# A change to a kernel

A Trainium2 kernel in raw Bass for eight cores. Each change is traced through the code before it is run; then its result is given, and at the end why.

## The inputs

From the reference program:

~~~python
D_MODEL = 1024
BATCH = 8
SEQ = 2048
DEPTH = 1
DEC_BATCH = 128
DEC_SEQ = 8
EPS = 1e-5
W_MIX = D_MODEL
W_CONV = W_MIX // 2
W_SSM = W_MIX - W_CONV
CONV_W = 3
SSM_H = 16
N_GROUPS = W_SSM // SSM_H
STATE_P = 64
D_FF = ((8 * D_MODEL // 3 + 255) // 256) * 256
def setup_inputs(seed: int = 0) -> dict:
    key = jax.random.key(seed)
    ks = jax.random.split(key, 26)
    nrm = jax.random.normal
    lam_im_base = math.pi * jnp.arange(STATE_P, dtype=jnp.float32)
    return {
        'x_prompt': nrm(ks[0], (BATCH, SEQ, D_MODEL), jnp.float32),
        'x_sample': nrm(ks[1], (DEC_BATCH, DEC_SEQ, D_MODEL), jnp.float32),
        'cache_conv': nrm(ks[2], (DEPTH, DEC_BATCH, CONV_W - 1, W_CONV), jnp.float32),
        'state_ssm_re': 0.5 * nrm(ks[3], (DEPTH, DEC_BATCH, N_GROUPS, STATE_P), jnp.float32),
        'state_ssm_im': 0.5 * nrm(ks[4], (DEPTH, DEC_BATCH, N_GROUPS, STATE_P), jnp.float32),
        'norm_mix': 1.0 + 0.02 * nrm(ks[5], (DEPTH, D_MODEL), jnp.float32),
        'w_in': nrm(ks[6], (DEPTH, D_MODEL, 3 * W_CONV + W_SSM), jnp.float32) * D_MODEL ** -0.5,
        'conv_w': nrm(ks[7], (DEPTH, CONV_W, W_CONV), jnp.float32) * CONV_W ** -0.5,
        'ssm_lam_re': -0.5 + 0.01 * nrm(ks[8], (DEPTH, N_GROUPS, STATE_P), jnp.float32),
        'ssm_lam_im': lam_im_base + 0.01 * nrm(ks[9], (DEPTH, N_GROUPS, STATE_P), jnp.float32),
        'ssm_log_dt': jax.random.uniform(ks[10], (DEPTH, N_GROUPS), jnp.float32,
                                         minval=math.log(1e-3), maxval=math.log(1e-1)),
        'ssm_b_re': nrm(ks[11], (DEPTH, N_GROUPS, STATE_P, SSM_H), jnp.float32) * (2 * SSM_H) ** -0.5,
        'ssm_b_im': nrm(ks[12], (DEPTH, N_GROUPS, STATE_P, SSM_H), jnp.float32) * (2 * SSM_H) ** -0.5,
        'ssm_c_re': nrm(ks[13], (DEPTH, N_GROUPS, SSM_H, STATE_P), jnp.float32) * STATE_P ** -0.5,
        'ssm_c_im': nrm(ks[14], (DEPTH, N_GROUPS, SSM_H, STATE_P), jnp.float32) * STATE_P ** -0.5,
        'ssm_d': nrm(ks[15], (DEPTH, W_SSM), jnp.float32),
        'w_glu': nrm(ks[16], (DEPTH, W_SSM, W_SSM), jnp.float32) * W_SSM ** -0.5,
        'b_glu': 0.01 * nrm(ks[17], (DEPTH, W_SSM), jnp.float32),
        'w_out': nrm(ks[18], (DEPTH, W_MIX, D_MODEL), jnp.float32) * W_MIX ** -0.5,
        'norm_ffn': 1.0 + 0.02 * nrm(ks[19], (DEPTH, D_MODEL), jnp.float32),
        'w_gate': nrm(ks[20], (DEPTH, D_MODEL, D_FF), jnp.float32) * D_MODEL ** -0.5,
        'w_up': nrm(ks[21], (DEPTH, D_MODEL, D_FF), jnp.float32) * D_MODEL ** -0.5,
        'w_down': nrm(ks[22], (DEPTH, D_FF, D_MODEL), jnp.float32) * D_FF ** -0.5,
        'norm_final': 1.0 + 0.02 * nrm(ks[23], (D_MODEL,), jnp.float32),
    }
~~~

## The kernel

This version passes the check below. Parts that the changes do not touch are left out, as marked.

~~~python
import math
from contextlib import ExitStack
from itertools import cycle
import numpy as np
import concourse.bass as bass
import concourse.mybir as mybir
from concourse.bass_utils import run_bass_kernel_spmd
F32 = mybir.dt.float32
BF16 = mybir.dt.bfloat16
AF = mybir.ActivationFunctionType
ALU = mybir.AluOpType
MUL, ADD, SUB = ALU.mult, ALU.add, ALU.subtract
NCORES = 8
D = 1024
DFF = 2816
NF = 22
EPS = 1e-5
NPOS = 2176
NTILE = 17
NC_ = 272
NCP = 256
INV2PI = 1.0 / (2.0 * math.pi)
TWO_PI = 6.2831845
MAGIC = 12582912.0
O_LR, O_LI, O_LD = 0, 16, 32
O_I9, O_DREP = 48, 64
NPT = 128
O_BR, O_BI, O_CR, O_CI = 128, 384, 640, 896
NPB = 1152
A_BG, A_CW, A_M, A_EPS, A_HPI, A_IOTA = 0, 4, 16, 18, 19, 20
NPA = 276
CH5 = [(lo, min(lo + 436, NPOS)) for lo in range(0, NPOS, 436)]
W_ORDER = [12, 13, 14, 15, 8, 4, 9, 5, 0, 10, 6, 1, 11, 7, 2, 3]
NWI = 6
SLOT = {m: n % NWI for n, m in enumerate(W_ORDER)}
class Sig:
    def __init__(self, sem, at, known):
        self.sem = sem
        self.at = at
        self.known = known
        self.n = 0
    def up(self, key, by=1):
        self.n += by
        self.at[key] = self.n
        return by
    def __call__(self, key):
        return self.sem, self.at[key] if self.known else 1
class Banks:
    def __init__(self):
        self.holder = [None] * 8
        self.of = {}
    def turn(self, b, key, sig, by):
        was = self.holder[b]
        self.holder[b] = (sig, by)
        self.of[key] = b
        return [] if was is None else [was[0](was[1])]
def build_nc():
    counts = {}
    program(counts, False)
    return program(counts, True)
def program(counts, known):
    nc = bass.Bass("TRN2", target_bir_lowering=False)
    dt_in = lambda n, s: nc.dram_tensor(n, s, F32, kind="ExternalInput").ap()
    dt_out = lambda n, s: nc.dram_tensor(n, s, F32, kind="ExternalOutput").ap()
# ... lines 65 to 81 left out
    x1_s = nc.dram_tensor("x1_s", [NPOS, D], F32, kind="Internal").ap()
    with ExitStack() as st, nc.allow_non_contiguous_dma(reason="small param layouts"):
        base = (nc.sbuf_base + 63) // 64 * 64
        room = nc.sbuf_usable_end - base - 64
        st.enter_context(nc.sbuf_tensor("slab", [128, room // 4], F32))
        T = lambda name, off, shape, dt=F32: nc.alloc_sbuf_tensor_at(name, list(shape), dt, offset=base + off)
        PSUM = st.enter_context(nc.psum_tensor("PSUM", [128, 8, 512], F32))
        def sig(name):
            return Sig(st.enter_context(nc.semaphore("s_" + name)), counts.setdefault(name, {}), known)
        XT = T("XT", 0, [128, 8, NPOS], BF16)
        MIX = [T("MIX%d" % k, 34816 + k * 4352, [128, NPOS], BF16) for k in range(8)]
        UB = [T("UB%d" % j, 69632 + j * 4352, [128, NPOS], BF16) for j in range(4)]
        BLT = T("BLT", 87040, [128, 4, 8, 2, 128], BF16)
        WOUT = [T("WOUT%d" % k, o, [128, D], BF16) for k, o in enumerate(
            (133888, 135936, 137984, 140032, 162560 + 4 * 2048, 162560 + 5 * 2048, 162560 + 2 * 2048, 112128))]
        VX = [T("VX%d" % i, 103424 + i * 10880, [128, 10, NC_]) for i in range(2)]
        XR = [T("XR%d" % i, o, [128, D]) for i, o in enumerate((
# ... lines 99 to 101 left out
        XN = [T("XN%d" % i, o, [128, D], BF16) for i, o in enumerate((119808, 121856, 158944, 192384))]
        ZR = [T("Z%d" % i, 125184 + i * 4352, [128, 2, 4, NC_], BF16) for i in range(2)]
        IDF = T("IDF", 123904, [128, 2, 128])
        G1B = T("G1B", 125184, [128, D])
        BDR = T("BDR", 67584, [128, 16, 32])
        NBDI = T("NBDI", 61472 + 2048, [128, 16, 32])
        COS = [T("COS%d" % i, 133888 + i * 8192, [128, 4, NCP]) for i in range(2)]
        SIN = [T("SIN%d" % i, 133888 + i * 8192 + 4096, [128, 4, NCP]) for i in range(2)]
# ... lines 110 to 112 left out
        PARP = T("PARP", 152320, [128, NPB - NPT])
        WIN = [T("WIN%d" % i, 162560 + i * 2048, [128, 8, 128], BF16) for i in range(NWI)]
        WGLU = T("WGLU", 162560, [128, 4, 512], BF16)
        KT = T("KT", 174848, [128, 4, 8, 128], BF16)
        CH = T("CH", 183040, [128, 16, 8, 2, 32], BF16)
        CA = [T("CA0", 60928, [128, 8, NC_])] * 3 + [T("CA3", 103424, [128, 8, NC_])]
        ZN = T("ZN", 150272 + 8192, [128, 2, 16, 16])
        GT = [T("GT%d" % i, 125184 + i * 1024, [128, 436], BF16) for i in range(4)]
        G2B = T("G2B", 69632, [128, D])
        JNK0 = T("JNK0", 67584, [128, D], BF16)
        PB = [T("PB%d" % i, o, [128, 8, 16, 16]) for i, o in enumerate((133888, 142080, 87040, 95232))]
        TB = [T("TB%d" % i, o, [128, 4112], BF16) for i, o in enumerate((53248, 183040))]
        CLR = T("CLR", 34816, [128, 16, 9, 16])
        CLI = T("CLI", 34816 + 9216, [128, 16, 9, 16])
        CLP = T("CLP", 143104, [128, 16, 9, 16])
        q_off = [61472]
        m_off = [199424]
        def qt(name, n=256):
            t = T(name, q_off[0], [128, n])
            q_off[0] += n * 4
            return t
        def mt(name, shape, dt=F32):
            n = 2 if dt == BF16 else 4
            for s in shape[1:]:
                n *= s
            t = T(name, m_off[0], shape, dt)
            m_off[0] = (m_off[0] + n + 31) // 32 * 32
            return t
        bbr, bbi, qb, qd = (qt(n) for n in ("bbr", "bbi", "qb", "qd"))
        PART = mt("PART", [128, NPT])
        PARA = mt("PARA", [128, NPA])
        H0 = mt("H0", [128, 2, 16, 16])
        XC = [mt("XC%d" % i, [128, 436]) for i in range(2)]
        CCH = mt("CCH", [128, 4, 2, 16])
        OSC = mt("OSC", [128, 4, 2, 17])
        IDB = mt("IDB", [128, 128], BF16)
        IDH = [T("IDH%d" % i, 65568 + 256 * i, [128, 128], BF16) for i in range(2)]
        SS = [mt("SS%d" % i, [128, NTILE]) for i in range(3)]
        RS = [mt("RS%d" % i, [128, NTILE]) for i in range(3)]
        L9R = mt("L9R", [128, 16, 9])
        L9I = mt("L9I", [128, 16, 9])
        RR = mt("RR", [128, 16])
        F8 = mt("F8", [128, 16])
        ZPO = mt("ZPO", [128, 2, 16])
# ... lines 157 to 159 left out
        ACT_ = [T("ACT%d" % f, 34816 + f * 4352, [128, NPOS], BF16) for f in range(NF)]
        WD = [T("WD%d" % f, 130560 + f * 2048, [128, D], BF16) for f in range(NF)]
        WGU = [T("WGU%d" % i, 175616 + i * 4096, [128, 2, 8, 128], BF16) for i in range(3)]
        SIL = [T("SIL%d" % i, 187904 + i * 1792, [128, 436]) for i in range(2)]
        G3B = T("G3B", 191488, [128, D])
        X1R = [T("X1R%d" % i, i * 4096, [128, D]) for i in range(4)]
        YO = [T("YO%d" % i, 16384 + i * 4096, [128, D]) for i in range(3)]
        JNK = T("JNK", 28672, [128, D], BF16)
        LDX = [sig("ldx%d" % i) for i in range(10)]
# ... lines 169 to 171 left out
        LDW = [sig("ldw%d" % i) for i in range(NWI)]
        LDGLU, LDWO, LDWD = sig("ldglu"), sig("ldwo"), sig("ldwd")
        LDGU = [sig("ldgu%d" % i) for i in range(3)]
        STX = [sig("stx%d" % i) for i in range(8)]
        LDX1 = [sig("ldx1_%d" % i) for i in range(4)]
        STY = [sig("sty%d" % i) for i in range(3)]
        STO = sig("sto")
        TR, PJ, BTP, KTM, EP, ES, YP, GL, WO, GU, DN = (
            sig(n) for n in ("tr", "pj", "btp", "ktm", "ep", "es", "yp", "gl", "wo", "gu", "dn"))
        PA, SQ, RT, XTA, UBA, MKA, KTA, TBA, XCA, HAL, CAA, GEL, ZHA, SGA, SLA = (
            sig(n) for n in ("pa", "sq", "rt", "xta", "uba", "mka", "kta", "tba", "xca", "hal", "caa", "gel",
                             "zha", "sga", "sla"))
        PV, RCP, XNV, XTV, VXV, LV, TPV, MXV, ZNV, GTV, X1V, ACV, Y1V, YOV, KTV, TBV = (
            sig(n) for n in ("pv", "rcp", "xnv", "xtv", "vxv", "lv", "tpv", "mxv", "znv", "gtv", "x1v",
                             "acv", "y1v", "yov", "ktv", "tbv"))
        PP, CHP = (sig(n) for n in ("pp", "chp"))
        BK = Banks()
        pt_ = lambda o, n: PART[:, o:o + n]
        pp_ = lambda o, n: PARP[:, o - NPT:o - NPT + n]
        HPI = PARA[:, A_HPI:A_HPI + 1]
        IOTA = PARA[:, A_IOTA:A_IOTA + NCP]
        M_ = [PARA[:, A_M:A_M + 1], PARA[:, A_M + 1:A_M + 2]]
# ... lines 194 to 215 left out
        def tensor(e):
# ... lines 217 to 232 left out
            def xt_ready(ci, q):
                t = need_t(q) - 1
                e.wait_ge(*XTA((ci, t, 0)))
                e.wait_ge(*xt_sig(ci, t, 1)((ci, t, 1)))
                if t > 0:
                    e.wait_ge(*xt_sig(ci, t - 1, 1)((ci, t - 1, 1)))
            def proj(ring, m, q, by, key):
                lo, hi = CH5[q]
                i = SLOT[m]
                b = next(ring)
                if q == 0:
                    e.wait_ge(*LDW[i](m))
                for w in BK.turn(b, ("pj", m, q), by, key):
                    e.wait_ge(*w)
                for k in range(8):
                    mm = e.matmul(PSUM[:, b, 0:hi - lo], lhsT=WIN[i][:, k, :], rhs=XT[:, k, lo:hi],
                                  start=(k == 0), stop=(k == 7))
                mm.then_inc(PJ.sem, PJ.up((m, q)))
            def cx(j, q):
                proj(four, 8 + j, q, XCA, (j, q))
                proj(four, 4 + j, q, VXV, (j, q))
            def bm(j):
                e.wait_ge(*TPV((j, 0)))
                for q in range(5):
                    proj(four, j, q, MXV, (j, q))
# ... lines 258 to 272 left out
            def e_sample():
                for k in range(4):
                    for w in BK.turn(4 + k, ("es", k), ZNV, "last"):
                        e.wait_ge(*w)
                for j in range(4):
# ... lines 278 to 287 left out
            def b_table(j, ring):
                e.wait_ge(*PV("tb1"))
                e.wait_ge(*PP(("idh", 1)))
                for g in range(4):
# ... lines 292 to 294 left out
                    for n in range(4):
                        lo = ((2 * g + n // 2) * 16 + 4 * j) * 32
                        for e_ in range(2):
                            mm = e.matmul(PSUM[:, b, n * 128:(n + 1) * 128],
                                          lhsT=TB[n % 2][:, lo + 16 - 16 * e_:lo + 144 - 16 * e_], rhs=IDH[e_][:, :],
                                          start=(e_ == 0), stop=(e_ == 1))
                    mm.then_inc(BTP.sem, BTP.up((j, g)))
            def k_table():
                b = next(four)
                for w in BK.turn(b, "kt", KTA, "last"):
                    e.wait_ge(*w)
                e.wait_ge(*PP("nbd1"))
                e.wait_ge(*PV("cli"))
                for j in range(4):
                    for k in range(4):
                        pr = 4 * j + k
                        for lt, rt, last in ((BDR, CLR, 0), (NBDI, CLI, 1)):
                            mm = e.matmul(PSUM[32 * k:32 * k + 32, b, j * 128:(j + 1) * 128], lhsT=lt[:, pr, :],
                                          rhs=rt[:, pr, 0:8, :].rearrange("p s h -> p (s h)"), start=(last == 0),
                                          stop=(last == 1), tile_position=(0, 32 * k), skip_group_check=True)
                mm.then_inc(KTM.sem, KTM.up("kt"))
            def y_out(j, ring):
                z = ZR[j % 2]
                e.wait_ge(*LV(("p1", j, 1)))
                e.wait_ge(*ZHA(("h", j)))
                if j == 0:
                    e.wait_ge(*KTA("last"))
                    e.wait_ge(*CHP("last"))
                for s in range(8):
                    b = next(ring)
# ... lines 325 to 336 left out
            def glu(q):
                lo, hi = CH5[q]
                e.wait_ge(*GEL((3, (hi - 1) // NC_)))
                for m in range(4):
                    b = next(eight)
                    for w in BK.turn(b, ("gl", q, m), SGA, (q, m)):
                        e.wait_ge(*w)
                    for k in range(4):
                        mm = e.matmul(PSUM[:, b, 0:hi - lo], lhsT=WGLU[:, k, m * 128:(m + 1) * 128],
                                      rhs=MIX[4 + k][:, lo:hi], start=(k == 0), stop=(k == 3))
                    mm.then_inc(GL.sem, GL.up((q, m)))
            def w_out(t):
                e.wait_ge(*GTV((last_q(t), 3)))
                for half in range(2):
                    b = next(eight)
                    for w in BK.turn(b, ("wo", t, half), X1V, (t, half)):
                        e.wait_ge(*w)
                    for k in range(8):
                        mm = e.matmul(PSUM[:, b, :], lhsT=MIX[k][:, t * 128:(t + 1) * 128],
                                      rhs=WOUT[k][:, half * 512:(half + 1) * 512], start=(k == 0), stop=(k == 7))
                    mm.then_inc(WO.sem, WO.up((t, half)))
            def gate_up(f, q):
                lo, hi = CH5[q]
                if q == 0:
                    e.wait_ge(*LDGU[f % 3](f))
                if f == 0:
                    xt_ready(1, q)
                for gi, by in ((0, SLA), (1, ACV)):
                    b = next(eight)
                    for w in BK.turn(b, ("gu", f, q, gi), by, (f, q)):
                        e.wait_ge(*w)
                    for k in range(8):
                        mm = e.matmul(PSUM[:, b, 0:hi - lo], lhsT=WGU[f % 3][:, gi, k, :], rhs=XT[:, k, lo:hi],
                                      start=(k == 0), stop=(k == 7))
                    mm.then_inc(GU.sem, GU.up((f, q, gi)))
            def down(t):
                if t == 0:
                    e.wait_ge(*LDWD(NF - 1))
                if t == 0:
                    e.wait_ge(*ACV((NF - 1, 4)))
                for half in range(2):
                    b = next(eight)
                    for w in BK.turn(b, ("dn", t, half), Y1V, (t, half)):
                        e.wait_ge(*w)
                    for f in range(NF):
                        mm = e.matmul(PSUM[:, b, :], lhsT=ACT_[f][:, t * 128:(t + 1) * 128],
                                      rhs=WD[f][:, half * 512:(half + 1) * 512], start=(f == 0), stop=(f == NF - 1))
                    mm.then_inc(DN.sem, DN.up((t, half)))
            for q, ts in enumerate((range(5), range(5, 8), range(8, 12), range(12, 17), ())):
                for t in ts:
                    tr(0, t)
                xt_ready(0, q)
                for j in range(4):
                    proj(eight, 12 + j, q, ub_sig(j), (j, q))
            b_table(0, eight)
            e_prompt(0)
            k_table()
            for q in range(5):
                cx(0, q)
                if q < 3:
                    b_table(q + 1, four)
            for i in range(4):
                if i:
                    bm(i - 1)
                    y_out(i - 1, four)
                if i < 3:
                    for q in range(4):
                        cx(i + 1, q)
                    e_prompt(i + 1)
                    cx(i + 1, 4)
            bm(3)
            e_sample()
            y_out(3, four)
            e.wait_ge(*LDGLU(3))
            for q in range(5):
                glu(q)
            e.wait_ge(*LDWO(6))
            for t in range(NTILE):
                w_out(t)
                if t >= 3:
                    tr(1, t - 3)
            tr(1, 14)
            gate_up(0, 0)
            tr(1, 15)
            gate_up(0, 1)
            tr(1, 16)
            for q in range(2, 5):
                gate_up(0, q)
            for f in range(1, NF):
                for q in range(5):
                    gate_up(f, q)
            for t in range(NTILE):
                down(t)
        def scalar(e):
            def sq(ci, t, x, junk):
                e.activation(out=junk, in_=x, func=AF.Square, accum_out=SS[ci][:, t:t + 1]).then_inc(
                    SQ.sem, SQ.up((ci, t)))
            def rt(ci, t, n):
                e.wait_ge(*SQ((ci, t + n - 1)))
                e.activation(out=RS[ci][:, t:t + n], in_=SS[ci][:, t:t + n], func=AF.Sqrt, scale=1.0 / D,
                             bias=PARA[:, A_EPS:A_EPS + 1]).then_inc(RT.sem, RT.up((ci, t)))
            def sq0(t):
                e.wait_ge(*LDX[t % 10](("x", t)))
                if t:
                    e.wait_ge(*SQ((0, t - 1)))
                sq(0, t, XR[t % 10][:, :], JNK0[:, :])
            def xt(ci, t, hh):
                b = BK.of["tr", ci, t, hh]
                e.wait_ge(*TR((ci, t, hh)))
                e.copy(out=XT[:, hh * 4:hh * 4 + 4, t * 128:(t + 1) * 128],
                       in_=PSUM[:, b, :].rearrange("p (k c) -> p k c", k=4)).then_inc(XTA.sem, XTA.up((ci, t, hh)))
            def xts(ci, t):
                for hh in range(2):
                    if xt_sig(ci, t, hh) is XTA:
                        xt(ci, t, hh)
            def ub(j, q):
                lo, hi = CH5[q]
                b = BK.of["pj", 12 + j, q]
                e.wait_ge(*PJ((12 + j, q)))
                e.copy(out=UB[j][:, lo:hi], in_=PSUM[:, b, 0:hi - lo]).then_inc(UBA.sem, UBA.up((j, q)))
            def ubs(q):
                for j in range(4):
                    ub(j, q)
            def mask(j, g):
                b = BK.of["bt", j, g]
                e.wait_ge(*BTP((j, g)))
                if (j, g) == (0, 0):
                    e.wait_ge(*PV("tb1"))
                e.copy(out=BLT[:, j, 2 * g:2 * g + 2, :, :].rearrange("p q r s -> p (q r s)"),
                       in_=PSUM[:, b, :]).then_inc(MKA.sem, MKA.up((j, g)))
            def masks(j):
                for g in range(4):
                    mask(j, g)
            def angles(j):
                if j < 2:
                    e.wait_ge(*PV("cli" if j else "tb0"))
                if j >= 2:
                    e.wait_ge(*LV(("sm", j - 2, 1)))
                for k in range(4):
                    pr = 4 * j + k
                    e.activation(out=SIN[j % 2][:, k, :], in_=IOTA, func=AF.Copy, scale=F8[:, pr:pr + 1]).then_inc(
                        TBA.sem, TBA.up(("a", j, k)))
            def sines(j):
                c, s = t3(COS[j % 2]), t3(SIN[j % 2])
                e.wait_ge(*TBV(("t", j)))
                e.activation(out=c, in_=s, func=AF.Abs).then_inc(TBA.sem, TBA.up(("abs", j)))
                e.wait_ge(*TBA(("abs", j)))
                e.activation(out=c, in_=c, func=AF.Sin, scale=-TWO_PI, bias=HPI).then_inc(TBA.sem, TBA.up(("cos", j)))
                e.activation(out=s, in_=s, func=AF.Sin, scale=TWO_PI).then_inc(TBA.sem, TBA.up(("sin", j)))
            def xc(j, q):
                lo, hi = CH5[q]
                b = BK.of["pj", 8 + j, q]
                e.wait_ge(*PJ((8 + j, q)))
                if (j, q) > (0, 1):
                    e.wait_ge(*VXV((j, q - 2) if q >= 2 else (j - 1, q + 3)))
                e.copy(out=XC[(5 * j + q) % 2][:, 0:hi - lo], in_=PSUM[:, b, 0:hi - lo]).then_inc(
                    XCA.sem, XCA.up((j, q)))
            def halo(j):
                v = VX[j % 2]
                e.wait_ge(*VXV((j, 4)))
                e.copy(out=v[:, 0:2, 1:NCP], in_=v[:, 8:10, 0:NCP - 1]).then_inc(HAL.sem, HAL.up(("h", j)))
                e.mul(out=v[:, 0:2, 0:1], in_=PARA[:, 0:2].unsqueeze(2), mul=0.0).then_inc(HAL.sem, HAL.up(("z", j)))
                e.copy(out=v[:, 0:2, NCP:NC_], in_=CCH[:, j, :, :]).then_inc(HAL.sem, HAL.up(("c", j)))
                e.copy(out=OSC[:, j, :, :], in_=v[:, 8:10, NCP - 1:NC_]).then_inc(HAL.sem, HAL.up(("o", j)))
            def tap(j):
                if j == 0:
                    e.wait_ge(*PV("cli"))
                    e.wait_ge(*CHP("last"))
                elif j < 3:
                    e.wait_ge(*MXV((j - 1, 4)))
                else:
                    e.wait_ge(*TPV((2, 0)))
                    e.wait_ge(*HAL(("o", 2)))
                e.activation(out=caf[j], in_=flat(VX[j % 2])[:, 2 * NC_:], func=AF.Copy,
                             scale=PARA[:, A_CW + 3 * j + 2:A_CW + 3 * j + 3]).then_inc(CAA.sem, CAA.up(j))
            def z_const(i):
                e.mul(out=ZR[i][:, :, :, 0:1], in_=PARA[:, 0:8].rearrange("p (a b c) -> p a b c", a=2, b=4),
                      mul=0.0).then_inc(ZHA.sem, ZHA.up(("c", i)))
            def z_h0(j):
                if j >= 2:
                    e.wait_ge(*YP((j - 2, 7)))
                e.copy(out=ZR[j % 2][:, :, :, NCP:NC_], in_=H0[:, :, 4 * j:4 * j + 4, :]).then_inc(
                    ZHA.sem, ZHA.up(("h", j)))
            def gelu(j):
                if j == 2:
                    e.wait_ge(*MXV((2, 4)))
                for s in range(8):
                    b = BK.of["y", j, s]
                    e.wait_ge(*YP((j, s)))
                    e.activation(out=MIX[4 + j][:, s * NC_:(s + 1) * NC_], in_=PSUM[:, b, 0:NC_],
                                 func=AF.Gelu_apprx_tanh).then_inc(GEL.sem, GEL.up((j, s)))
            e.dma_start(out=PART[:, :], in_=parb_d[:, 0:NPT]).then_inc(LDPT.sem, LDPT.up(0, 16))
            e.dma_start(out=PARA[:, :], in_=para_d).then_inc(LDPA.sem, LDPA.up(0, 16))
            e.wait_ge(*PP("idf"))
            e.activation(out=ZPO[:, 0, 0:1], in_=idf[:, 0:1], func=AF.Exp).then_inc(PA.sem, PA.up("warm"))
            e.wait_ge(*LDPT(0))
            e.activation(out=f2(dtp), in_=pt_(O_LD, 16), func=AF.Exp).then_inc(PA.sem, PA.up("dtp"))
            e.wait_ge(*PV("aap"))
            e.activation(out=f2(RR), in_=f2(aap), func=AF.Exp, scale=8.0).then_inc(PA.sem, PA.up("RR"))
            sq0(0)
            e.wait_ge(*PV("L9e"))
            e.activation(out=t3(L9R), in_=t3(L9R), func=AF.Exp).then_inc(PA.sem, PA.up("L9R"))
            e.wait_ge(*PV("p90s"))
            e.activation(out=t3(p9[1]), in_=t3(p9[0]), func=AF.Abs).then_inc(PA.sem, PA.up("p91a"))
            e.wait_ge(*PA("p91a"))
            e.activation(out=t3(p9[1]), in_=t3(p9[1]), func=AF.Sin, scale=-TWO_PI, bias=HPI).then_inc(
                PA.sem, PA.up("p91c"))
            e.activation(out=t3(p9[0]), in_=t3(p9[0]), func=AF.Sin, scale=TWO_PI).then_inc(PA.sem, PA.up("p90s"))
            sq0(1)
            rt(0, 0, 2)
            sq0(2)
            sq0(3)
            rt(0, 2, 2)
            xts(0, 0)
            xts(0, 1)
            sq0(4)
            sq0(5)
            rt(0, 4, 2)
            xts(0, 2)
            xts(0, 3)
            sq0(6)
            sq0(7)
            rt(0, 6, 2)
            xts(0, 4)
            sq0(8)
            sq0(9)
            rt(0, 8, 2)
            ubs(0)
            for t in range(5, 8):
                xts(0, t)
            sq0(10)
            sq0(11)
            rt(0, 10, 2)
            ubs(1)
            for t in range(8, 12):
                xts(0, t)
            sq0(12)
            sq0(13)
            rt(0, 12, 2)
            ub(0, 2)
            sq0(14)
            ub(1, 2)
            sq0(15)
            rt(0, 14, 2)
            ub(2, 2)
            sq0(16)
            rt(0, 16, 1)
            ub(3, 2)
            angles(0)
            for t in range(12, 17):
                xts(0, t)
            ubs(3)
            sines(0)
            ubs(4)
            masks(0)
            e.wait_ge(*XNV((0, 16)))
            e.wait_ge(*LDH0(0))
            z_const(0)
            z_h0(0)
            z_const(1)
            z_h0(1)
            b = BK.of["kt"]
            e.wait_ge(*KTV("kt"))
            e.wait_ge(*PP("kt0"))
            for k in range(4):
                pq = slice(32 * k, 32 * k + 32)
                for e_ in range(2):
                    cs = slice(32 * k + 16 * e_, 32 * k + 16 * e_ + 16)
                    e.activation(out=KT[pq, :, :, cs], in_=kv(b)[pq], func=AF.Copy, scale=M_[e_][pq]).then_inc(
                        KTA.sem, KTA.up("last" if (k, e_) == (3, 1) else (k, e_)))
            for q in range(5):
                xc(0, q)
                if q == 0:
                    angles(1)
                if q < 3:
                    masks(q + 1)
            e.wait_ge(*LDCC(0))
            halo(0)
            for i in range(4):
                if i:
                    xc(i, 4)
                    halo(i)
                if 0 < i < 3:
                    angles(i + 1)
                if i == 3:
                    tap(3)
                if i:
                    gelu(i - 1)
                if i < 3:
                    tap(i)
                if i < 3:
                    xc(i + 1, 0)
                    xc(i + 1, 1)
                    if i:
                        z_h0(i + 1)
                    sines(i + 1)
                    xc(i + 1, 2)
                    xc(i + 1, 3)
            gelu(3)
            for q in range(5):
                lo, hi = CH5[q]
                for m in range(4):
                    b = BK.of["gl", q, m]
                    e.wait_ge(*GL((q, m)))
                    if q:
                        e.wait_ge(*GTV((q - 1, m)))
                    e.activation(out=GT[m][:, 0:hi - lo], in_=PSUM[:, b, 0:hi - lo], func=AF.Sigmoid,
                                 bias=PARA[:, A_BG + m:A_BG + m + 1]).then_inc(SGA.sem, SGA.up((q, m)))
            for t in range(NTILE):
                e.wait_ge(*X1V((t, 1)))
                if t >= 4:
                    e.wait_ge(*TR((1, t - 4, 1)))
                sq(1, t, X2[t % 8][:, :], XN[t % 4][:, :])
                rt(1, t, 1)
                if t >= 3:
                    xts(1, t - 3)
            def silu(f, q):
                lo, hi = CH5[q]
                n = 5 * f + q
                b = BK.of["gu", f, q, 0]
                e.wait_ge(*GU((f, q, 0)))
                if n >= 2:
                    e.wait_ge(*ACV(((n - 2) // 5, (n - 2) % 5)))
                e.activation(out=SIL[n % 2][:, 0:hi - lo], in_=PSUM[:, b, 0:hi - lo], func=AF.Silu).then_inc(
                    SLA.sem, SLA.up((f, q)))
            xts(1, 14)
            xts(1, 15)
            xts(1, 16)
            for f in range(NF):
                for q in range(5):
                    silu(f, q)
            for t in range(NTILE):
                e.wait_ge(*Y1V((t, 1)))
                sq(2, t, X1R[t % 4][:, :], JNK[:, :])
                rt(2, t, 1)
        def vector(e):
            def tt(o, a, b, op, key, *after):
                for k in after:
                    e.wait_ge(*PV(k))
                e.tensor_tensor(out=o, in0=a, in1=b, op=op).then_inc(PV.sem, PV.up(key))
            def rnd(o, a, key, *after):
                for k in after:
                    e.wait_ge(*PV(k))
                e.tensor_scalar(out=o, in0=a, scalar1=MAGIC, scalar2=MAGIC, op0=ADD, op1=SUB).then_inc(
                    PV.sem, PV.up(key))
            def less1(o, a, key, *after):
                for k in after:
                    e.wait_ge(*PV(k))
                e.tensor_scalar(out=o, in0=a, scalar1=-1.0, scalar2=None, op0=ADD).then_inc(PV.sem, PV.up(key))
            def quot0(p, lr, li, s0, s1):
                tt(s0, lr, lr, MUL, p + "s0")
                tt(s1, li, li, MUL, p + "s1")
                tt(s0, s0, s1, ADD, p + "s", p + "s1")
                e.wait_ge(*PV(p + "s"))
                e.reciprocal(out=s0, in_=s0).then_inc(PV.sem, PV.up(p + "r"))
            def quot1(p, nr, Li, lr, li, o_r, o_i, s0, s1, *after):
                tt(o_r, nr, lr, MUL, p + "a", p + "r", *after)
                tt(s1, Li, li, MUL, p + "b")
                tt(o_i, Li, lr, MUL, p + "e")
                tt(o_r, o_r, s1, ADD, p + "c", p + "b")
                tt(s1, nr, li, MUL, p + "f", p + "c")
                tt(o_r, o_r, s0, MUL, p + "qr", p + "c")
                tt(o_i, o_i, s1, SUB, p + "g", p + "f")
                tt(o_i, o_i, s0, MUL, p + "qi", p + "g")
            def rcp(ci, t, n):
                e.wait_ge(*RT((ci, t)))
                e.reciprocal(out=RS[ci][:, t:t + n], in_=RS[ci][:, t:t + n]).then_inc(RCP.sem, RCP.up((ci, t)))
            def xn0(t, n=2):
                rcp(0, t, n)
                e.wait_ge(*RCP((0, t)))
                for u in range(t, t + n):
                    if u == 0:
                        e.wait_ge(*LDG1(0))
                    if u >= 4:
                        e.wait_ge(*TR((0, u - 4, 1)))
                    e.scalar_tensor_tensor(out=XN[u % 4][:, :], in0=XR[u % 10][:, :], scalar=RS[0][:, u:u + 1],
                                           in1=G1B[:, :], op0=MUL, op1=MUL).then_inc(XNV.sem, XNV.up((0, u)))
            def xn1(t):
                rcp(1, t, 1)
                e.wait_ge(*RCP((1, t)))
                e.scalar_tensor_tensor(out=XN[t % 4][:, :], in0=X2[t % 8][:, :], scalar=RS[1][:, t:t + 1],
                                       in1=G2B[:, :], op0=MUL, op1=MUL).then_inc(XNV.sem, XNV.up((1, t)))
            def xt(ci, t):
                if xt_sig(ci, t, 1) is XTA:
                    return
                b = BK.of["tr", ci, t, 1]
                e.wait_ge(*TR((ci, t, 1)))
                e.tensor_copy(out=XT[:, 4:8, t * 128:(t + 1) * 128],
                              in_=PSUM[:, b, :].rearrange("p (k c) -> p k c", k=4)).then_inc(
                    XTV.sem, XTV.up((ci, t, 1)))
            def turn(j):
                e.wait_ge(*TBA(("a", j, 3)))
                e.tensor_scalar(out=t3(COS[j % 2]), in0=t3(SIN[j % 2]), scalar1=MAGIC, scalar2=MAGIC, op0=ADD,
                                op1=SUB).then_inc(TBV.sem, TBV.up(("r", j)))
            def unturn(j):
                e.wait_ge(*TBV(("r", j)))
                e.tensor_tensor(out=t3(SIN[j % 2]), in0=t3(SIN[j % 2]), in1=t3(COS[j % 2]), op=SUB).then_inc(
                    TBV.sem, TBV.up(("t", j)))
            def vx(j, q):
                lo, hi = CH5[q]
                b = BK.of["pj", 4 + j, q]
                e.wait_ge(*PJ((4 + j, q)))
                e.wait_ge(*XCA((j, q)))
                if j == 1 and q == 0:
                    e.wait_ge(*TR((0, 16, 1)))
                if j >= 2 and q == 0:
                    e.wait_ge(*HAL(("o", j - 2)))
                e.tensor_tensor(out=flat(VX[j % 2])[:, 2 * NC_ + lo:2 * NC_ + hi], in0=PSUM[:, b, 0:hi - lo],
                                in1=XC[(5 * j + q) % 2][:, 0:hi - lo], op=MUL).then_inc(VXV.sem, VXV.up((j, q)))
            def mix(j, q):
                lo, hi = CH5[q]
                b = BK.of["pj", j, q]
                e.wait_ge(*PJ((j, q)))
                e.tensor_tensor(out=MIX[j][:, lo:hi], in0=PSUM[:, b, 0:hi - lo], in1=caf[j][:, lo:hi],
                                op=MUL).then_inc(MXV.sem, MXV.up((j, q)))
            def taps(j, k):
                vf = flat(VX[j % 2])
                if k == 1:
                    e.wait_ge(*HAL(("c", j)))
                    e.wait_ge(*CAA(j))
                else:
                    e.wait_ge(*TPV((j, 1)))
                e.scalar_tensor_tensor(out=caf[j], in0=vf[:, k * NC_:k * NC_ + 8 * NC_],
                                       scalar=PARA[:, A_CW + 3 * j + k:A_CW + 3 * j + k + 1], in1=caf[j], op0=MUL,
                                       op1=ADD).then_inc(TPV.sem, TPV.up((j, k)))
            def scan_part(j, hk, part):
                c, s, z = COS[j % 2], SIN[j % 2], ZR[j % 2]
                ks = slice(2 * hk, 2 * hk + 2)
                cb = c[:, ks, :].unsqueeze(1).to_broadcast([128, 2, 2, NCP])
                sn = s[:, ks, :].unsqueeze(1).to_broadcast([128, 2, 2, NCP])
                ev = PSUM[:, 4 + 2 * hk:6 + 2 * hk, :].rearrange("p k (r c) -> p r k c", r=2)
                if part == 0:
                    if (j, hk) == (0, 0):
                        e.wait_ge(*PV("cli"))
                    if hk == 0:
                        e.wait_ge(*EP(j))
                        e.wait_ge(*TBA(("sin", j)))
                    e.tensor_tensor(out=f4(S1), in0=ev, in1=cb, op=MUL).then_inc(LV.sem, LV.up(("s1", j, hk)))
                    if j or hk:
                        e.wait_ge(*LV(("p1", j, 0) if hk else ("p1", j - 1, 1)))
                    e.tensor_tensor(out=f4(S2), in0=ev, in1=sn, op=MUL).then_inc(LV.sem, LV.up(("s2", j, hk)))
                if part == 1:
                    e.wait_ge(*LV(("s2", j, hk)))
                    e.tensor_tensor(out=S3[:, 0], in0=S1[:, 0], in1=S2[:, 1], op=ADD).then_inc(
                        LV.sem, LV.up(("a", j, hk)))
                    e.tensor_tensor(out=S3[:, 1], in0=S1[:, 1], in1=S2[:, 0], op=SUB).then_inc(
                        LV.sem, LV.up(("b", j, hk)))
                if part == 2:
                    e.wait_ge(*LV(("b", j, hk)))
                    for ri in range(2):
                        for kk in range(2):
                            pr = 4 * j + 2 * hk + kk
                            e.tensor_tensor_scan(out=S1[:, ri, kk, :], data0=RR[:, pr:pr + 1].to_broadcast([128, NCP]),
                                                 data1=S3[:, ri, kk, :], initial=0.0, op0=MUL, op1=ADD).then_inc(
                                LV.sem, LV.up(("sc" if ri + kk == 2 else (ri, kk), j, hk)))
                if part == 3:
                    e.wait_ge(*LV(("sc", j, hk)))
                    e.tensor_tensor(out=f4(S2), in0=f4(S1), in1=cb, op=MUL).then_inc(LV.sem, LV.up(("cm", j, hk)))
                    e.tensor_tensor(out=f4(S3), in0=f4(S1), in1=sn, op=MUL).then_inc(LV.sem, LV.up(("sm", j, hk)))
                if part == 4:
                    e.wait_ge(*LV(("sm", j, hk)))
                    if hk == 0:
                        if j < 2:
                            e.wait_ge(*ZHA(("h", j)))
                        else:
                            e.wait_ge(*YP((j - 2, 7)))
                    two = (((S2, 0), (S3, 1), SUB), ((S3, 0), (S2, 1), ADD))
                    for ri, (a, b, op) in enumerate(two):
                        e.tensor_tensor(out=z[:, ri, ks, 1:NCP], in0=a[0][:, a[1], :, 0:NCP - 1],
                                        in1=b[0][:, b[1], :, 0:NCP - 1], op=op).then_inc(
                            LV.sem, LV.up(("z%d" % ri, j, hk)))
                        e.tensor_tensor(out=ZPO[:, ri, 4 * j + 2 * hk:4 * j + 2 * hk + 2],
                                        in0=a[0][:, a[1], :, NCP - 1], in1=b[0][:, b[1], :, NCP - 1],
                                        op=op).then_inc(LV.sem, LV.up(("p%d" % ri, j, hk)))
            def first_half(i):
                scan_part(i, 0, 0)
                vx(i, 4)
                mix(i - 1, 0)
                mix(i - 1, 1)
                scan_part(i, 0, 1)
                mix(i - 1, 2)
                scan_part(i, 0, 2)
                mix(i - 1, 3)
                mix(i - 1, 4)
                scan_part(i, 0, 3)
                if i < 3:
                    turn(i + 1)
                if i == 3:
                    taps(3, 1)
                    taps(3, 0)
                scan_part(i, 0, 4)
                if i < 3:
                    unturn(i + 1)
            lrp, lip = pt_(O_LR, 16), pt_(O_LI, 16)
            e.wait_ge(*LDPT(0))
            quot0("P", lrp, lip, f2(ta), f2(tb))
            e.wait_ge(*PA("dtp"))
            tt(f2(aap), lrp, f2(dtp), MUL, "aap")
            e.scalar_tensor_tensor(out=f2(tup), in0=lip, scalar=INV2PI, in1=f2(dtp), op0=MUL, op1=MUL).then_inc(
                PV.sem, PV.up("tup"))
            e.wait_ge(*LDPA(0))
            tt(t3(p9[0]), u9(tup), i9, MUL, "p90", "tup")
            rnd(t3(p9[1]), t3(p9[0]), "p91r", "p90")
            tt(t3(L9R), u9(aap), i9, MUL, "L9e")
            tt(t3(p9[0]), t3(p9[0]), t3(p9[1]), SUB, "p90s", "p91r")
            e.tensor_scalar(out=f2(inv), in0=f2(tup), scalar1=8.0, scalar2=None, op0=MUL).then_inc(PV.sem, PV.up("inv"))
            rnd(f2(F8), f2(inv), "F8r", "inv")
            tt(f2(F8), f2(inv), f2(F8), SUB, "F8", "F8r")
            e.wait_ge(*PA("p90s"))
            tt(t3(L9I), t3(L9R), t3(p9[0]), MUL, "L9I")
            tt(t3(L9R), t3(L9R), t3(p9[1]), MUL, "L9R", "L9I")
            less1(f2(tup), L9R[:, :, 1], "Pn", "L9R")
            quot1("P", f2(tup), L9I[:, :, 1], lrp, lip, f2(qr), f2(qi), f2(ta), f2(tb), "Pn")
            xn0(0)
            xn0(2)
            xt(0, 1)
            e.wait_ge(*LDPP(0))
            tt(w16(bbr), h16(O_BR), b16(qr), MUL, "d0", "Pqi")
            tt(w16(qb), h16(O_BI), b16(qi), MUL, "d1")
            tt(w16(bbi), h16(O_BI), b16(qr), MUL, "d2")
            tt(w16(qd), h16(O_BR), b16(qi), MUL, "d3")
            tt(f2(bbr), f2(bbr), f2(qb), SUB, "bbr", "d3")
            tt(f2(bbi), f2(bbi), f2(qd), ADD, "bbi")
            xn0(4)
            xt(0, 3)
            tt(f4(PB[0]), l8q(L9R), b8(bbr), MUL, "pb0", "bbi")
            xn0(6)
            tt(f4(PB[1]), l8q(L9I), b8(bbi), MUL, "pb1")
            xn0(8)
            xt(0, 5)
            e.wait_ge(*PP("tz"))
            tt(tbo(0), pbo(0), pbo(1), SUB, "tb0", "pb1")
            xn0(10)
            xt(0, 7)
            tt(f4(PB[3]), l8q(L9I), b8(bbr), MUL, "pb3")
            xt(0, 9)
            xt(0, 11)
            xn0(12)
            tt(f4(PB[2]), l8q(L9R), b8(bbi), MUL, "pb2")
            xn0(14)
            xt(0, 13)
            xn0(16, 1)
            tt(tbo(1), pbo(2), pbo(3), ADD, "tb1", "pb2")
            xt(0, 15)
            turn(0)
            unturn(0)
            e.wait_ge(*LDPC(0))
            e.wait_ge(*XNV((0, 16)))
            tt(f4(CLR), c4(O_CR), l4(L9R), MUL, "clr0")
            tt(f4(CLP), c4(O_CI), l4(L9I), MUL, "clp")
            tt(f4(CLI), c4(O_CR), l4(L9I), MUL, "cli0")
            tt(f4(CLR), f4(CLR), f4(CLP), SUB, "clr", "clp")
            tt(f4(CLP), c4(O_CI), l4(L9R), MUL, "clq", "clr")
            tt(f4(CLI), f4(CLI), f4(CLP), ADD, "cli", "clq")
            b = BK.of["kt"]
            e.wait_ge(*KTM("kt"))
            e.tensor_tensor(out=kv(b)[:, :, 0, :], in0=kv(b)[:, :, 0, :],
                            in1=pt_(O_DREP, 64).rearrange("p (j h) -> p j h", j=4), op=ADD).then_inc(
                KTV.sem, KTV.up("kt"))
            scan_part(0, 0, 0)
            scan_part(0, 0, 1)
            scan_part(0, 0, 2)
            vx(0, 0)
            scan_part(0, 0, 3)
            vx(0, 1)
            turn(1)
            scan_part(0, 0, 4)
            unturn(1)
# ... lines 905 to 940 left out
            for ri, (c0, c1, op) in enumerate(((L9R, L9I, SUB), (L9I, L9R, ADD))):
# ... lines 942 to 948 left out
                for j in range(4):
                    e.tensor_tensor(out=z4(ri)[:, j], in0=z4(ri)[:, j], in1=es[:, ri, j], op=ADD).then_inc(
                        ZNV.sem, ZNV.up("last" if (ri, j) == (1, 3) else (ri, j)))
            for q in range(5):
                lo, hi = CH5[q]
# ... lines 954 to 1001 left out
        def gpsimd(e):
            def load_win(n):
                i, m = n % NWI, W_ORDER[n]
                if n >= NWI:
                    e.wait_ge(*PJ((W_ORDER[n - NWI], 4)))
                e.dma_start(out=WIN[i][:, :, :].rearrange("p k c -> p (k c)"), in_=win_d[m]).then_inc(
                    LDW[i].sem, LDW[i].up(m, 16))
            def load_gu(f):
                if f >= 3:
                    e.wait_ge(*GU((f - 3, 4, 1)))
                e.dma_start(out=WGU[f % 3][:, :, :, :].rearrange("p a k c -> p (a k c)"), in_=wgu_d[f]).then_inc(
                    LDGU[f % 3].sem, LDGU[f % 3].up(f, 16))
            def load_wd(f):
                e.dma_start(out=WD[f][:, :], in_=wd_d[f]).then_inc(LDWD.sem, LDWD.up(f, 16))
            def load_wout(k):
                e.dma_start(out=WOUT[k][:, :], in_=wout_d[k]).then_inc(LDWO.sem, LDWO.up(k, 16))
# ... lines 1018 to 1055 left out
            e.wait_ge(*TR((0, 15, 1)))
            e.wait_ge(*BTP((3, 3)))
            e.memset(CH[:, :, :, :, :].rearrange("p a b c d -> p (a b c d)").bitcast(F32), 0.0).then_inc(
                PP.sem, PP.up("ch0"))
            e.wait_ge(*PP("ch0"))
            e.wait_ge(*PV("cli"))
            for e_ in range(2):
                ps = slice(e_ * 64, e_ * 64 + 64)
                cs = slice(e_ * 16, e_ * 16 + 16)
                e.tensor_copy(out=CH[ps, :, :, 0, cs], in_=CLR[ps, :, 1:9, :]).then_inc(CHP.sem, CHP.up((0, e_)))
                e.wait_ge(*CHP((0, e_)))
                e.tensor_scalar(out=CH[ps, :, :, 1, cs], in0=CLI[ps, :, 1:9, :], scalar1=-1.0, scalar2=1.0, op0=MUL,
                                op1=MUL).then_inc(CHP.sem, CHP.up("last" if e_ else (1, e_)))
                e.wait_ge(*CHP("last" if e_ else (1, e_)))
            for i in range(4):
                for n in ((10, 11), (12, 13, 14), (15,), ())[i]:
# ... lines 1072 to 1106 left out
        def sync(e):
            def load_x(t):
                if t >= 10:
                    e.wait_ge(*XNV((0, t - 10)))
                e.dma_start(out=XR[t % 10][:, :], in_=x_d[t * 128:(t + 1) * 128, :]).then_inc(
                    LDX[t % 10].sem, LDX[t % 10].up(("x", t), 16))
            def load_x2(t):
                e.dma_start(out=X2[t % 8][:, :], in_=x_d[t * 128:(t + 1) * 128, :]).then_inc(
                    LDX2[t % 8].sem, LDX2[t % 8].up(t, 16))
            def load_x1(t):
                e.dma_start(out=X1R[t % 4][:, :], in_=x1_s[t * 128:(t + 1) * 128, :]).then_inc(
                    LDX1[t % 4].sem, LDX1[t % 4].up(t, 16))
# ... lines 1119 to 1139 left out
            e.dma_start(out=zp_o, in_=ZPO[:, :, :].rearrange("p a b -> p (a b)")).then_inc(STO.sem, STO.up(2, 16))
            e.wait_ge(*ZNV("last"))
            e.dma_start(out=zn_o, in_=ZN[:, :, :, :].rearrange("p a b c -> p (a b c)")).then_inc(
                STO.sem, STO.up(0, 16))
# ... lines 1144 to 1179 left out
_NC_CACHE = {}
def kernel(x_prompt, x_sample, cache_conv, state_ssm_re, state_ssm_im,
# ... lines 1182 to 1188 left out
    def pl(a):
        a = f(a).reshape((16, 2, 64) + np.shape(a)[3:])
        a = np.moveaxis(a, 0, 2)
        return a.reshape(128, -1)
# ... lines 1193 to 1199 left out
    parb = np.concatenate([
        pl(ssm_lam_re), pl(ssm_lam_im), ld_p, np.tile(np.arange(16, dtype=np.float32), (128, 1)),
# ... lines 1202 to 1255 left out
~~~

## The check

Each version is built for the chip and then run in the instruction-level simulator with its race detector on. The run must end, and the outputs must be finite and agree with the reference within bounds. A version can fail by a data race, a semaphore race, a deadlock, NaN or inf, wrong values, a read of memory that it has not written, or a refusal by the build. The simulator fills memory that was never written with NaN and refuses most reads of bytes that still belong to an earlier tile. The race detector takes semaphore waits and drains, with what follows from them, as order. Queue order serves between TensorE's matmuls and transposes, except in the row-tile case below; on another engine it does not order a compute instruction's write after an earlier compute instruction's read, whatever the distance. It also counts as data races, when nothing orders them, two engines on one PSUM bank and 32-partition quadrant, reads included; two matmuls from different row tiles of one tiling mode into one bank and quadrant; and two Pool instructions in which different Q7 cores both read or both write the same 16 partitions, the cores being counted from each operand's start partition. A wait on an engine's compute instruction covers its earlier compute instructions. Most reads of SBUF or PSUM bytes last written under another tensor's name are refused, padding included.

## Change 1, to the kernel above

~~~diff
--- before.py
+++ after.py
@@ -500,8 +500,8 @@
                 e.copy(out=OSC[:, j, :, :], in_=v[:, 8:10, NCP - 1:NC_]).then_inc(HAL.sem, HAL.up(("o", j)))
             def tap(j):
                 if j == 0:
-                    e.wait_ge(*PV("cli"))
-                    e.wait_ge(*CHP("last"))
+                    e.wait_ge(*BTP((3, 3)))
+                    e.wait_ge(*KTM("kt"))
                 elif j < 3:
                     e.wait_ge(*MXV((j - 1, 4)))
                 else:
@@ -746,6 +746,8 @@
             def mix(j, q):
                 lo, hi = CH5[q]
                 b = BK.of["pj", j, q]
+                if (j, q) == (0, 0):
+                    e.wait_ge(*CHP("last"))
                 e.wait_ge(*PJ((j, q)))
                 e.tensor_tensor(out=MIX[j][:, lo:hi], in0=PSUM[:, b, 0:hi - lo], in1=caf[j][:, lo:hi],
                                 op=MUL).then_inc(MXV.sem, MXV.up((j, q)))
~~~

### Trace

1. The diff has two hunks.
Hunk 1, scalar `tap(0)`: `PV("cli")` and `CHP("last")` are replaced by `BTP((3, 3))` and `KTM("kt")`. It touches the guard on the write of `caf[0]` (CA0) and the read of VX[0].
Hunk 2, vector `mix(0, 0)`: `CHP("last")` is added before the PJ wait. It guards the write of MIX[0].

2. Bytes of CA0: offset 60928, 8 x 272 x 4 = 8704, so 60928 to 69632. Earlier tenants:
- TB0, 53248 to 61472, shares 544 bytes.
- bbr, bbi, qb, qd fill 61472 to 65568, with NBDI over the last 2048 of these.
- IDH fills 65568 to 66080.
- BDR and JNK0 fill 67584 to 69632.
CLR (34816 to 44032) and CLI (44032 to 53248) are outside CA0, so the Pool reads that CHP ends are not reads of CA0.

3. Does `tap(0)` still wait for every reader in CA0? TB0 and IDH are read by the `b_table` matmuls, the last of which carry `BTP.up((j, g))` at (3,3). BDR and NBDI are read in `k_table`, whose last matmul increments KTM. The TensorE page has matmuls complete in program order, so each increment covers the earlier ones. JNK0 is written by scalar's own `sq0`; BDR replaced it before `k_table`. The tensor waits are direct and sufficient.

4. Could a vector read of bbr or bbi be open once `PV("cli")` goes? `k_table` itself runs `e.wait_ge(*PV("cli"))` before its matmuls, so KTM carries that order. Scalar also passes `angles(1)`, whose line for j = 1 is `e.wait_ge(*PV("cli" if j else "tb0"))`, before `tap(0)`. The dropped wait was a duplicate.

5. Pool's work on BDR, NBDI, IDH and TB is in lines left out (1018 to 1055). The printed consumers bound it: `k_table` waits `PP("nbd1")`, `b_table` waits `PP(("idh", 1))` and `PV("tb1")`, and the vector write of TB waits `PP("tz")`. A wait on an engine's compute instruction covers its earlier compute instructions, so BTP and KTM bring these too. The printed Pool code after that point touches CH, CLR and CLI only.

6. Who relied on the old CHP wait? CH is filled by Pool from CLR and CLI, and MIX[0] to MIX[3] (34816 to 52224) overwrite those bytes. Formerly the order ran CHP, `tap(0)`, CAA(0), `taps(0, 1)`, then the mixes. That chain is gone, so MIX[0] over CLR would be a write after an unordered Pool read. Hunk 2 puts the wait on the writer.

7. Is `mix(0, 0)` the first writer there? `first_half(1)` runs `scan_part(1,0,0)`, `vx(1, 4)`, `mix(0, 0)`, `mix(0, 1)`, and on to `mix(0, 4)`. Later trips take j = 1, 2; j = 3 comes last. Vector has waited by then, so MIX[1], bytes 39168 to 43520 of CLR, and MIX[2] and MIX[3] in CLI follow. The calls in lines 905 to 940 are not printed. The tensor reads of CLR and CLI precede PJ((0,0)) on the same queue.

8. MIX[4] starts at 52224 and shares 1024 bytes with CLI, and scalar writes it in `gelu(0)`. Scalar no longer waits for CHP directly. `gelu(0)` waits `YP((0, s))`, and `y_out(0)` first runs `e.wait_ge(*CHP("last"))` on tensor. CHP, then YP, then gelu: ordered. MIX[5] at 56576 follows later, after BTP.

9. Can the waits cycle? Pool's CHP work needs `TR((0, 15, 1))`, `BTP((3, 3))` and `PV("cli")`. BTP (3,3) needs `masks` on scalar and banks released by `vx(0, q)`, all ahead of `mix(0, 0)`. Scalar has run `masks(3)`, which waits BTP((3,3)), before `halo(0)`. KTM was consumed through KTV for KT. Neither new scalar wait can stall, and Pool needs nothing from vector after `cli` to reach CHP "last".

10. Semaphore values: BTP and KTM rise on tensor only, and CHP on Pool only. Pool waits after each CHP step, so value 4 means all four copies. Keys "kt", (3,3) and "last" all exist for the counting pass.

11. Data for `tap(0)`: VX[0] rows 2 on come from `vx(0, 0..4)`, and `halo(0)` waits `VXV((0, 4))` before. `taps(0, 1)` still waits `CAA(0)` and `HAL(("c", 0))`. No new operand or tile name appears.

12. No fault is found. The riskiest new overlap is Pool's copy out of CLR beside the earlier `tap(0)` and the MIX[0] write. CA0 lies outside CLR and CLI, and `e.wait_ge(*CHP("last"))` in `mix(0, 0)` closes the write. `gelu(0)` is closed through `y_out(0)`. The residual doubt lies in unprinted Pool and vector lines. The forecast is a pass.

Verdict before the run: it passes the check (chance of passing: 93 in 100).

### Result

The version passed the check. It also gave the right result on a Trainium2 chip.

## Why change 1 passed

A near version failed with a data race:

~~~text
RaceCondition: Single-core race (core 0)
WRITE(MIX0_44) without proper synchronization with prior op READ(CLR_127) which is Pool instruction #32, but this WRITE is only synchronized with Pool instructions through #26.
Prior Instruction I-8002 :  PL TensorCopy out=[dt.bfloat16@CH_111_set:[[8192, 64], [64, 128], [1, 16]]] in=[dt.float32@CLR_127_set+16:[[2304, 64], [144, 16], [1, 128]]]  update:S[s_chp]++1
Current Instruction I-6982 : DVE TensorTensor out=[dt.bfloat16@MIX0_44_set:[[2176, 128], [1, 436]]] in=[dt.float32@PSUM_set+512:[[4096, 128], [1, 436]], dt.float32@CA0_112_set:[[2176, 128], [1, 436]]] op=AluOpType.mult  update:S[s_mxv]++1
~~~

From that version to this one:

~~~diff
--- before.py
+++ after.py
@@ -747,4 +747,6 @@
                 lo, hi = CH5[q]
                 b = BK.of["pj", j, q]
+                if (j, q) == (0, 0):
+                    e.wait_ge(*CHP("last"))
                 e.wait_ge(*PJ((j, q)))
                 e.tensor_tensor(out=MIX[j][:, lo:hi], in0=PSUM[:, b, 0:hi - lo], in1=caf[j][:, lo:hi],
~~~

The easiest place to break is the write of MIX[0]. It lies at 34816 to 39168, wholly inside CLR (34816 to 44032), and Pool copies `CLR[ps, :, 1:9, :]` into CH. Before the change `CHP("last")` reached the vector engine through `tap(0)`, then `CAA(0)`, which `taps(0, 1)` waits for. Moving `tap(0)` to `BTP((3, 3))` and `KTM("kt")` cuts that chain.

The added `e.wait_ge(*CHP("last"))` in `mix(0, 0)` restores it at the first mix. `CHP("last")` covers Pool's four instructions that read CLR and CLI, and the later vector mixes follow the wait.

The near version lacked only those two lines. Its message names WRITE(MIX0_44) by a DVE TensorTensor against READ(CLR_127) by Pool instruction #32, a TensorCopy into CH, with order known only through #26. The rule is in the check: such a cross-engine write after a read needs a semaphore wait, a drain or what follows from them.

The new waits in `tap(0)` suffice for CA0 (60928 to 69632): CLR and CLI end at 53248, and the last readers there of TB0, IDH, BDR and NBDI are tensor matmuls, ended by BTP and KTM. `gelu(0)` writes MIX[4] over CLI's last 1024 bytes, but follows YP, and `y_out(0)` waits for `CHP("last")`. The chip run was also right.

The trace in hindsight. The forecast was right. Steps 6 and 7 decided it: the old route CHP, `tap(0)`, CAA(0), `taps(0, 1)` was found cut, and the wait was placed ahead of the first MIX write. The near version's race is the pair step 6 describes. Two details are false, and neither changes the forecast. Step 9 ends by saying that Pool needs nothing from vector after `cli`, yet the same step names `vx(0, q)`, which vector runs after `cli`, among the needs of BTP (3,3); it lies ahead of `mix(0, 0)`, so no cycle follows. Step 7 places MIX[2] in CLI, but its first 512 bytes (43520 to 44032) lie in CLR; the same wait covers them. The other recounted extents agree: CA0 has 8704 bytes, TB0 shares 544 of them, MIX[4] shares 1024 with CLI, and MIX[1] overlaps CLR from 39168 to 43520. Step 5 rested on left-out Pool lines and bounded them by printed waits; step 7 left the vector lines 905 to 940 open. The pass settles both doubts for the simulator's checks.

To carry over. When a wait is taken off one engine, list the later writes on other engines that were ordered only through it, by overlapping byte ranges, and check that each still has a path from the last reader.
